# A change to a kernel

A Trainium2 kernel in raw Bass for eight cores. Each change is traced through the code before it is run; then its result is given, and at the end why.

## The inputs

From the reference program:

~~~python
D_MODEL = 1024
BATCH = 16
SEQ = 2048
DEPTH = 1
HEAD_DIM = 64
DIFF_HEADS = 4
DIFF_VDIM = 2 * HEAD_DIM
DIL_HEADS = 8
DIL_CONFIGS = ((128, 1), (512, 4), (2048, 16))
DIFF_WIDTH = DIFF_HEADS * DIFF_VDIM
DIL_WIDTH = DIL_HEADS * HEAD_DIM
MIX_WIDTH = DIFF_WIDTH + DIL_WIDTH
DIFF_QK_COLS = DIFF_HEADS * 2 * HEAD_DIM
IN_COLS = 2 * DIFF_QK_COLS + DIFF_WIDTH + 3 * DIL_WIDTH
D_FF = 2816
ROPE_THETA = 500000.0
ROPE_DIM = HEAD_DIM // 4
BLOCK = 128
EPS = 1e-5
def setup_inputs(seed: int = 0) -> dict:
    key = jax.random.key(seed)
    ks = jax.random.split(key, 20)
    f32 = jnp.float32
    def nrm(k, shape, scale):
        return jax.random.normal(k, shape, f32) * scale
    def gain(k, shape):
        return 1.0 + 0.02 * jax.random.normal(k, shape, f32)
    return {
        "x": jax.random.normal(ks[0], (BATCH, SEQ, D_MODEL), f32),
        "positions": jnp.broadcast_to(jnp.arange(SEQ, dtype=jnp.int32), (BATCH, SEQ)),
        "ffn1_norm": gain(ks[1], (DEPTH, D_MODEL)),
        "ffn1_gate": nrm(ks[2], (DEPTH, D_MODEL, D_FF), D_MODEL ** -0.5),
        "ffn1_up": nrm(ks[3], (DEPTH, D_MODEL, D_FF), D_MODEL ** -0.5),
        "ffn1_down": nrm(ks[4], (DEPTH, D_FF, D_MODEL), D_FF ** -0.5),
        "mix_norm": gain(ks[5], (DEPTH, D_MODEL)),
        "w_in": nrm(ks[6], (DEPTH, D_MODEL, IN_COLS), D_MODEL ** -0.5),
        "lambda_q1": nrm(ks[7], (DEPTH, HEAD_DIM), 0.1),
        "lambda_k1": nrm(ks[8], (DEPTH, HEAD_DIM), 0.1),
        "lambda_q2": nrm(ks[9], (DEPTH, HEAD_DIM), 0.1),
        "lambda_k2": nrm(ks[10], (DEPTH, HEAD_DIM), 0.1),
        "subln_gain": gain(ks[11], (DEPTH, DIFF_VDIM)),
        "w_out": nrm(ks[12], (DEPTH, MIX_WIDTH, D_MODEL), MIX_WIDTH ** -0.5),
        "ffn2_norm": gain(ks[13], (DEPTH, D_MODEL)),
        "ffn2_gate": nrm(ks[14], (DEPTH, D_MODEL, D_FF), D_MODEL ** -0.5),
        "ffn2_up": nrm(ks[15], (DEPTH, D_MODEL, D_FF), D_MODEL ** -0.5),
        "ffn2_down": nrm(ks[16], (DEPTH, D_FF, D_MODEL), D_FF ** -0.5),
        "final_norm": gain(ks[17], (D_MODEL,)),
    }
~~~

## The kernel

This version passes the check below. Parts that the changes do not touch are left out, as marked.

~~~python
import math
from contextlib import ExitStack
import numpy as np
import ml_dtypes
import concourse.bass as bass
import concourse.mybir as mybir
from concourse.bass_utils import run_bass_kernel_spmd
F32 = mybir.dt.float32
BF16 = mybir.dt.bfloat16
I32 = mybir.dt.int32
ALU = mybir.AluOpType
AF = mybir.ActivationFunctionType
AX = mybir.AxisListType
NCORES = 8
NSEQ = 2
D = 1024
S = 2048
DFF = 2816
NCH = DFF // 128
NT = S // 128
EPS = 1e-5
GROUPS = [range(0, 4), range(4, 8), range(8, 12), range(12, 16), range(16, 22)]
NG = len(GROUPS)
GROUP_OF = [g for g, grp in enumerate(GROUPS) for _ in grp]
NHEAD = 3
FFN_ORDER = [(c, tq) for tq in range(4) for c in range(NHEAD)] + [(c, tq) for c in range(NHEAD, NCH) for tq in range(4)]
FFN_POS = {ct: i for i, ct in enumerate(FFN_ORDER)}
NIT = len(FFN_ORDER)
LAMBDA_INIT = 0.8 - 0.6 * math.exp(-0.3 * 0)
PI = math.pi
PIC = 3.1415925
def ring_round(f, c, n):
    return f * len(range(c % n, NCH, n)) + c // n + 1
def ring_before(f, c, n):
    if c >= n:
        return f, c - n
    if f == 0:
        return None
    return f - 1, range(c % n, NCH, n)[-1]
NU = 8
PRE = 20
class Step:
    def __init__(self, u, kind, qt, m):
        self.u, self.kind, self.qt, self.m = u, kind, qt, m
        if kind == "A":
            self.jj = max(0, m - 4 * qt)
            self.width = 512 - 128 * self.jj
            self.masked = m >= 4 * qt
        else:
            self.blocks = dil_blocks(kind, qt)
            self.width = 128 * len(self.blocks)
            self.masked = True
        self.last = kind == "A" and m == 4 * qt + 3
def dil_blocks(kind, qt):
    if kind == "d1":
        return [(512 * qt + 128 * j, 512 * qt + 128 * j, 1, 4 * qt + j, j) for j in range(4)]
    if kind == "b1":
        return [(512 * qt + 128 * (j - 1), 512 * qt + 128 * j, 1, 4 * qt + j - 1, j) for j in range(4) if 4 * qt + j > 0]
    if kind == "d4":
        return [(512 * qt + r, 512 * qt + r, 4, 4 * qt + r, r) for r in range(4)]
    if kind == "b4":
        return [(512 * (qt - 1) + r, 512 * qt + r, 4, 4 * (qt - 1) + r, r) for r in range(4)]
    return [(4 * qt + r, 4 * qt + r, 16, 4 * qt + r, 4 * qt + r) for r in range(4)]
STEPS = []
# ... lines 65 to 75 left out
NS = len(STEPS)
LAG = 3
def running(flags):
    out = [0]
    for f in flags:
        out.append(out[-1] + int(f))
    return out
MASKS = running(st.masked for st in STEPS)
VALUES = running(st.kind != "d16" for st in STEPS)
TILE_OF = running(st.last for st in STEPS)
# ... lines 86 to 98 left out
FILL = fill_plan()
TURN = [None] * NS
USE_ITEM, USE_TURN, USES = {}, {}, []
# ... lines 102 to 118 left out
NUSE = len(USES)
ITEMS = running(w == "p" for w in USES)
TURNS = running(w == "t" for w in USES)
ROPE_AT = {UNIT0[0] + 20: 1}
for _u in range(1, NU - 1):
    ROPE_AT[UNIT0[_u] + (32 if _u < 4 else 13)] = _u + 1
def build_nc():
    nc = bass.Bass("TRN2", target_bir_lowering=False)
    es = ExitStack()
    def din(name, shape, dt=F32):
        return nc.dram_tensor(name, list(shape), dt, kind="ExternalInput").ap()
    x_in = din("x", [NSEQ, S, D])
    pos_in = din("positions", [NSEQ, S], I32)
    g_ffn1 = din("ffn1_norm", [1, D])
    w1g = din("ffn1_gate", [NCH, 128, D])
# ... lines 134 to 151 left out
    y_out = nc.dram_tensor("y", [NSEQ, S, D], F32, kind="ExternalOutput").ap()
    gains = (g_ffn1, g_mix, g_ffn2, g_fin)
    ffn_w = ((w1g, w1u, w1d), (w2g, w2u, w2d))
    def sb(name, shape, dt):
        return es.enter_context(nc.sbuf_tensor(name, list(shape), dt))
    x_sb = sb("x_sb", [128, NT, D], F32)
    hT = sb("hT", [128, 8, S], BF16)
    hb = sb("hb", [128, 2, D], BF16)
    junk = sb("junk", [128, D], BF16)
    ss = sb("ss", [128, 2, NT], F32)
    rstd = sb("rstd", [128, 2, NT], F32)
    ident = sb("ident", [128, 128], BF16)
    maskb = sb("maskb", [128, 256], BF16)
    onesb = sb("onesb", [128, 64], BF16)
    invf = sb("invf", [128, 2], F32)
    epsc = sb("epsc", [128, 1], F32)
    lamt = sb("lamt", [128, 4, 64], F32)
    lams = sb("lams", [128, 4], F32)
    neglam = sb("neglam", [128, 1], F32)
    gcol = sb("gcol", [128, 1], F32)
# ... lines 172 to 187 left out
    PT = U16[:, 0:4096].rearrange("p (s h t) -> p s h t", s=4, h=2)
# ... lines 189 to 194 left out
    QK = U16[:, 33824:42016].rearrange("p (s t) -> p s t", s=4)
    CS = U16[:, 42016:44064].rearrange("p (s t) -> p s t", s=2)
    RR = U16[:, 44064:46112].rearrange("p (s t) -> p s t", s=2)
    win = U16[:, 46112:52256].rearrange("p (s c f) -> p s c f", s=6, c=8)
    wout = [U16[:, 33824:37920].rearrange("p (s f) -> p s f", s=4), U16[:, 46112:50208].rearrange("p (s f) -> p s f", s=4)]
    gain_b = U16[:, 50208:52256].bitcast(F32)
    xst = U16[:, 46112:52256].bitcast(F32).rearrange("p (s f) -> p s f", s=3)
    vx = x_sb[:, 12:16, :].rearrange("p (s a) b -> p s (a b)", s=2).bitcast(BF16).rearrange("p s (d b c) -> p s d b c", d=2, b=16)
    V4, V16 = vx[:, :, 0], vx[:, :, 1]
    tmpj = junk[:].bitcast(F32).rearrange("p (j c) -> p j c", j=4)
    rt = hb[:].rearrange("p a b -> p (a b)").bitcast(F32).rearrange("p (a b) -> p a b", a=2)
    x_dram = nc.dram_tensor("x_spill", [4, 128, D], F32, kind="Internal").ap()
    v_dram = nc.dram_tensor("v_turn", [2, S, 128], BF16, kind="Internal").ap()
    pall = es.enter_context(nc.psum_tensor("pall", [128, 8, 512], F32))
    pb = [pall[:, i, :] for i in range(8)]
    pt = [[pb[i].bitcast(BF16) for i in two] for two in ((0, 1), (2, 3), (2, 3))]
    pt7 = pb[7].bitcast(BF16)
    pflat = pall[:].rearrange("p a b -> p (a b)")
    def sem(name):
        return es.enter_context(nc.semaphore(name))
    d_ident, d_xt = sem("d_ident"), [sem(f"d_xt{i}") for i in range(3)]
    d_const, d_lam, d_gain, d_wout = sem("d_const"), sem("d_lam"), sem("d_gain"), sem("d_wout")
    d_x = [sem(f"d_x{t}") for t in range(NT)]
    d_wg = [sem(f"d_wg{i}") for i in range(4)]
    d_wu = [sem(f"d_wu{i}") for i in range(4)]
    d_wd = [sem(f"d_wd{i}") for i in range(6)]
    d_pos = sem("d_pos")
    d_win = [sem(f"d_win{i}") for i in range(6)]
    d_out = [sem(f"d_out{i}") for i in range(4)]
    d_gain_f = sem("d_gain_f")
# ... lines 225 to 230 left out
    pe_u, pe_s, pe_av, pe_o = sem("pe_u"), sem("pe_s"), sem("pe_av"), sem("pe_o")
    act_sq, act_lg, act_rt, act_hT, act_silu = sem("act_sq"), sem("act_lg"), sem("act_rt"), sem("act_hT"), sem("act_silu")
    act_fsq, act_flg, act_frt = sem("act_fsq"), sem("act_flg"), sem("act_frt")
    act_lam, act_sin, act_e = sem("act_lam"), sem("act_sin"), sem("act_e")
    act_l4, act_r4, act_y, act_r = sem("act_l4"), sem("act_r4"), sem("act_y"), sem("act_r")
    act_pj = sem("act_pj")
    dve_init, dve_hb, dve_hT = sem("dve_init"), sem("dve_hb"), sem("dve_hT")
    dve_aT, dve_y, dve_rt, dve_o, dve_os = sem("dve_aT"), sem("dve_y"), sem("dve_rt"), sem("dve_o"), sem("dve_os")
    dve_one, dve_tt, dve_ro, dve_m = sem("dve_one"), sem("dve_tt"), sem("dve_ro"), sem("dve_m")
    dve_rd, dve_t, dve_q, dve_ss, dve_x = sem("dve_rd"), sem("dve_t"), sem("dve_q"), sem("dve_ss"), sem("dve_x")
    pool_an = sem("pool_an")
    def use_count(s, n):
        return s * NUSE + n + 1
    def item_made(s, u, k):
        return use_count(s, USE_ITEM[12 * u + k])
    def item_done(s, u, k):
        return s * ITEMS[NUSE] + ITEMS[USE_ITEM[12 * u + k] + 1]
    def wait_taken(e, s, n):
        if USES[n] == "p":
            e.wait_ge(act_pj, s * ITEMS[NUSE] + ITEMS[n + 1])
        else:
            e.wait_ge(dve_tt, s * TURNS[NUSE] + TURNS[n + 1])
    def values_done(s, i):
        return s * VALUES[NS] + VALUES[i + 1]
    def of_parity(s, u):
        return s * 4 + u // 2 + 1
    def dil_of_parity(s, u):
        return s * 2 + (u - 4) // 2 + 1
    GATHERS, SCATTERS = 20, 4
    block = es.enter_context(nc.Block())
    def sp_gain(e, tn):
        if tn > 0:
            e.wait_ge(dve_hb, 16 * tn)
        e.dma_start(out=gain_b if tn % 3 == 2 else gain_a, in_=gains[tn % 3].partition_broadcast(128)).then_inc(d_gain, 16)
    def sp_x(e, s, t):
        if s > 0:
            e.wait_ge(dve_os, 16 * (s - 1) + t + 1)
        e.dma_start(out=x_sb[:, t, :], in_=x_in[s, t * 128:(t + 1) * 128, :]).then_inc(d_x[t], 16)
    def sp_gather(e, s, u, qk):
        par = u % 2
        for hf in range(2):
            ts = slice(hf * 1024, (hf + 1) * 1024)
            r0 = 64 * hf + 32 * qk
            e.dma_start(out=RR[r0:r0 + 32, 0, :], in_=QK[48:80, 2 * par + qk, ts]).then_inc(d_ga[par], 16)
            for k in range(4):
                p0 = 48 + 8 * (k ^ 1)
                e.dma_start(out=RR[r0 + 8 * k:r0 + 8 * k + 8, 1, :],
                            in_=QK[p0:p0 + 8, 2 * par + qk, ts]).then_inc(d_ga[par], 16)
# ... lines 279 to 298 left out
                e.wait_ge(dve_hb, 16 * (3 * s + 2))
            if u >= 6:
                e.wait_ge(pe_av, values_done(s, UNIT0[u - 1] - 1))
            e.dma_start(out=V4[:, par].rearrange("p (m r) c -> p m (r c)", m=4),
                        in_=v_dram[par].rearrange("(m i r) c -> i m (r c)", m=4, r=4)).then_inc(d_vl[par], 16)
            e.dma_start(out=V16[:, par].rearrange("p b c -> p (b c)"),
                        in_=v_dram[par].rearrange("(i r) c -> i (r c)", r=16)).then_inc(d_vl[par], 16)
    @block.sync
    def _(e):
        sp_x(e, 0, 0)
        e.dma_start(out=ident[:], in_=c_ident).then_inc(d_ident, 16)
        sp_gain(e, 0)
        for t in range(1, 4):
            sp_x(e, 0, t)
        for a, b in ((maskb, c_mask), (invf, c_invf)):
            e.dma_start(out=a[:], in_=b).then_inc(d_const, 16)
        for i, lap in enumerate((lq1, lk1, lq2, lk2)):
            e.dma_start(out=lamt[:, i, :], in_=lap.partition_broadcast(128)).then_inc(d_lam, 16)
        e.dma_start(out=gcol[:], in_=subln.rearrange("o e -> e o")).then_inc(d_lam, 16)
        e.wait_ge(d_wu[NHEAD - 1], 16)
        for t in range(4, NT):
            sp_x(e, 0, t)
        for s in range(NSEQ):
            if s > 0:
                for k in range(4):
                    e.wait_ge(d_out[k], 16 * 4 * s)
            for hf in range(2):
                e.dma_start(out=posi[64 * hf:64 * hf + 64, :],
                            in_=pos_in[s, hf * 1024:(hf + 1) * 1024].partition_broadcast(64)).then_inc(d_pos, 16)
            sp_gain(e, 3 * s + 1)
            for b in range(12, 16):
                e.wait_ge(dve_y, ((2 * s + 1) * NG - 1) * 32 + 2 * b + 2)
                e.dma_start(out=x_dram[b - 12], in_=x_sb[:, b, :]).then_inc(d_xs, 16)
            for u in range(NU):
                sp_unit(e, s, u)
            e.wait_ge(pe_u, item_made(s, NU - 1, 11))
            sp_gain(e, 3 * s + 2)
            e.wait_ge(dve_ro, 6 * NU * (s + 1))
            e.dma_start(out=gain_f, in_=g_fin.partition_broadcast(128)).then_inc(d_gain_f, 16)
            for b in range(12, 16):
                e.wait_ge(pe_av, values_done(s, UNIT0[7 if b < 14 else 8] - 1))
                e.dma_start(out=x_sb[:, b, :], in_=x_dram[b - 12]).then_inc(d_xr[b - 12], 16)
            if s + 1 < NSEQ:
                sp_gain(e, 3 * s + 3)
                for t in range(NT):
                    if t >= 3:
                        e.wait_ge(dve_hb, 16 * (3 * s + 3) + t - 2)
                    e.dma_start(out=xst[:, t % 3, :], in_=x_in[s + 1, t * 128:(t + 1) * 128, :]).then_inc(d_xt[t % 3], 16)
            for t in range(NT):
                e.wait_ge(dve_os, 16 * s + t + 1)
                e.dma_start(out=y_out[s, t * 128:(t + 1) * 128, :], in_=ostage[:, t % 4, :]).then_inc(d_out[t % 4], 16)
                if s + 1 < NSEQ:
                    sp_x(e, s + 1, t)
        for k in range(4):
            e.wait_ge(d_out[k], 16 * 4 * NSEQ)
    def pool_gate_up(e, f, c):
        held = ring_before(f, c, 4)
        if held:
            e.wait_ge(pe_gate, held[0] * NIT + FFN_POS[held[1], 3] + 1)
        e.dma_start(out=wg_r[c % 4], in_=ffn_w[f % 2][0][c]).then_inc(d_wg[c % 4], 16)
        if held:
            e.wait_ge(pe_up, held[0] * NIT + FFN_POS[held[1], 3] + 1)
        e.dma_start(out=wu_r[c % 4], in_=ffn_w[f % 2][1][c]).then_inc(d_wu[c % 4], 16)
    def pool_down(e, f, c):
        held = ring_before(f, c, 6)
        if held:
            e.wait_ge(pe_down, (held[0] * NG + GROUP_OF[held[1]] + 1) * 32)
        e.dma_start(out=wd_r[:, c % 6], in_=ffn_w[f % 2][2][c * 128:(c + 1) * 128, :]).then_inc(d_wd[c % 6], 16)
    def pool_ffn_head(e, f):
        if f % 2:
            e.wait_ge(pe_av, VALUES[NS] * (f // 2 + 1))
        for c in range(NHEAD if f == 0 else NHEAD + 1):
            pool_gate_up(e, f, c)
    def pool_ffn_body(e, f):
        if f == 0:
            e.wait_ge(d_x[7], 16)
            pool_gate_up(e, f, NHEAD)
        for c in range(NHEAD):
            pool_down(e, f, c)
        for c in range(NHEAD, NCH):
            if c > NHEAD:
                pool_gate_up(e, f, c)
            pool_down(e, f, c)
    def pool_win(e, s, u):
        cols = (u, 4 + u, 8 + u) if u < 4 else (8 + u, 12 + u, 16 + u)
        for k, col in enumerate(cols):
            n = 3 * u + k
            if u >= 2:
                e.wait_ge(pe_u, item_made(s, u - 2, 4 * k + 3))
            e.dma_start(out=win[:, n % 6].rearrange("p c f -> p (c f)"), in_=w_in[col]).then_inc(d_win[n % 6], 16)
    def pool_scale(e, s, t):
        tg, k = 16 * s + t, t % 2
        e.wait_ge(act_r4, tg + 1)
        if t >= 2:
            e.wait_ge(pe_u, use_count(s, USE_TURN[t - 2]))
        e.tensor_tensor(out=an[:, k], in0=am[:, k], in1=rs4[:, k, :].unsqueeze(2).to_broadcast([128, 4, 128]),
                        op=ALU.mult).then_inc(pool_an, 1)
# ... lines 396 to 409 left out
    def _(e):
        pool_ffn_head(e, 0)
        for s in range(NSEQ):
            pool_ffn_body(e, 2 * s)
            pool_win(e, s, 0)
            pool_win(e, s, 1)
            pool_mixer(e, s)
            pool_ffn_head(e, 2 * s + 1)
            pool_ffn_body(e, 2 * s + 1)
            if s + 1 < NSEQ:
                pool_ffn_head(e, 2 * s + 2)
    def pe_turn(e, tn, t):
        k, i = t % 2, tn * 16 + t
        e.wait_ge(dve_hb, i + 1)
        if i == 0:
            e.wait_ge(d_ident, 16)
        if t >= 2:
            pe_hT_block(e, tn, t - 2)
        else:
            if tn % 3 == 2:
                e.wait_ge(act_e, NS * (tn // 3 + 1))
            elif tn % 3 == 1:
                e.wait_ge(dve_aT, (2 * (tn // 3) + 1) * NIT)
            elif tn > 0:
                e.wait_ge(act_silu, 2 * (tn // 3) * NIT)
        for dc in range(8):
            ins = e.transpose(pt[tn % 3][k][:, dc * 128:(dc + 1) * 128], hb[:, k, dc * 128:(dc + 1) * 128], ident[:])
        ins.then_inc(pe_tr, 1)
    def pe_hT_block(e, tn, t):
        if tn == 0:
            e.wait_ge(dve_hT, t + 1)
        else:
            e.wait_ge(act_hT, (tn - 1) * 16 + t + 1)
    def pe_gate_up(e, f, c, tq):
        it = f * NIT + FFN_POS[c, tq]
        k = it % 2
        ts = slice(tq * 512, (tq + 1) * 512)
        e.wait_ge(d_wg[c % 4], 16 * ring_round(f, c, 4))
        if it >= 2:
            e.wait_ge(act_silu, it - 1)
        for dc in range(8):
            ins = e.matmul(pb[k], lhsT=wg_r[c % 4][:, dc * 128:(dc + 1) * 128], rhs=hT[:, dc, ts], start=dc == 0, stop=dc == 7)
        ins.then_inc(pe_gate, 1)
        e.wait_ge(d_wu[c % 4], 16 * ring_round(f, c, 4))
        if it >= 2:
            e.wait_ge(dve_aT, it - 1)
        for dc in range(8):
            ins = e.matmul(pb[2 + k], lhsT=wu_r[c % 4][:, dc * 128:(dc + 1) * 128], rhs=hT[:, dc, ts], start=dc == 0, stop=dc == 7)
        ins.then_inc(pe_up, 1)
    def pe_y_block(e, f, g, b):
        grp = GROUPS[g]
        if b == 0:
            for cc in grp:
                e.wait_ge(d_wd[cc % 6], 16 * ring_round(f, cc, 6))
        if b % 4 == 0:
            e.wait_ge(dve_aT, f * NIT + max(FFN_POS[cc, b // 4] for cc in grp) + 1)
        for dh in range(2):
            yi = (f * NG + g) * 32 + b * 2 + dh
            if yi >= 4:
                e.wait_ge(dve_y, yi - 3)
            for cc in grp:
                ins = e.matmul(pb[4 + yi % 4], lhsT=aT[:, cc % 8, b * 128:(b + 1) * 128],
                               rhs=wd_r[:, cc % 6, dh * 512:(dh + 1) * 512], start=cc == grp[0], stop=cc == grp[-1])
            ins.then_inc(pe_down, 1)
    def pe_ffn_head(e, f, tn, turned):
        for tq in range(4):
            for t in range(max(turned, 4 * tq), 4 * tq + 4):
                if t == 4 * tq and tq > 0:
                    e.wait_ge(act_silu, f * NIT + FFN_POS[NHEAD - 1, tq - 1] + 1)
                pe_turn(e, tn, t)
            pe_hT_block(e, tn, 4 * tq + 3)
            if turned == NT and tq == 0:
                pe_hT_block(e, tn, NT - 1)
                if f % 2 == 1:
                    e.wait_ge(dve_o, 32 * (f // 2 + 1))
            for c in range(NHEAD):
                pe_gate_up(e, f, c, tq)
    def pe_ffn_body(e, f):
        for c in range(NHEAD, NCH):
            for tq in range(4):
                pe_gate_up(e, f, c, tq)
            g = GROUP_OF[c]
            if c == GROUPS[g][-1] and g < NG - 1:
                for b in range(NT):
                    pe_y_block(e, f, g, b)
    def pe_item(e, s, item):
# ... lines 496 to 498 left out
        w = (3 * u + kind) % 6
        bank = pb[4 + item % 4] if item < PRE else pb[7]
        if item == 0:
            e.wait_ge(dve_y, (2 * s + 1) * NG * 32)
# ... lines 503 to 508 left out
        if u == 0 and kind == 0:
            pe_hT_block(e, 3 * s + 1, 4 * idx + 3)
        if kind < 2:
            for dc in range(8):
                ins = e.matmul(bank, lhsT=win[:, w, dc, :], rhs=hT[:, dc, idx * 512:(idx + 1) * 512], start=dc == 0, stop=dc == 7)
        else:
            for b in range(4):
                t0 = idx * 512 + b * 128
                for dc in range(8):
                    ins = e.matmul(bank[:, b * 128:(b + 1) * 128], lhsT=hT[:, dc, t0:t0 + 128], rhs=win[:, w, dc, :],
                                   start=dc == 0, stop=dc == 7)
        ins.then_inc(pe_u, 1)
    def pe_turn_tile(e, s, t):
        wait_taken(e, s, USE_TURN[t] - 1)
        e.wait_ge(pool_an, 16 * s + t + 1)
        for j in range(4):
            ins = e.transpose(pt7[:, j * 128:(j + 1) * 128], an[:, t % 2, j, :], ident[:])
        ins.then_inc(pe_u, 1)
    def pe_scores(e, s, i):
        st = STEPS[i]
# ... lines 529 to 536 left out
        if st.kind == "A":
            q0 = st.qt * 512 + 128 * st.jj
            for c in range(2):
                ps = slice(64 * c, 64 * c + 64)
                ins = e.matmul(pb[2 * kp + c][:, 0:st.width], lhsT=Kt[ps, st.m * 128:(st.m + 1) * 128],
                               rhs=Qt[ps, q0:(st.qt + 1) * 512], start=True, stop=True)
        else:
            for n, (k0, q0, d, v, o) in enumerate(st.blocks):
                for h in range(2):
                    ps = slice(64 * h, 64 * h + 64)
                    ins = e.matmul(pb[2 * kp + h][:, 128 * n:128 * n + 128], lhsT=Kt[ps, k0:k0 + 127 * d + 1:d],
                                   rhs=Qt[ps, q0:q0 + 127 * d + 1:d], start=True, stop=True)
        ins.then_inc(pe_s, 1)
    def pe_values_diff(e, s, i):
        st = STEPS[i]
# ... lines 552 to 558 left out
        for j in range(st.jj, 4):
            for c in range(2):
                n = 2 * j + c
                if st.m == 0 and n % 3 == 0:
                    if t == 0:
                        wait_taken(e, s, PRE - 1)
                    else:
                        e.wait_ge(dve_q, 4 * (16 * s + t - 1) + 2 + n // 3)
                ins = e.matmul(pb[4 + n // 3][:, n % 3 * 129:n % 3 * 129 + 129],
                               lhsT=PT[:, slot, c, (j - st.jj) * 128:(j - st.jj + 1) * 128], rhs=V1[:, par, st.m, :],
                               start=st.m == 0 and n % 3 == 0, stop=False, skip_group_check=True)
        ins.then_inc(pe_av, 1)
    def pe_values_dil(e, s, i):
        st = STEPS[i]
        par, slot = st.u % 2, (s * NS + i) % 4
        t = 4 * (st.u - 4) + st.qt
        X, Y = pb[4 + 2 * (t % 2)], pb[5]
# ... lines 576 to 586 left out
        V = V1 if st.kind in ("d1", "b1") else V4
# ... lines 588 to 594 left out
        for h in range(2):
# ... lines 596 to 598 left out
            else:
                out, rhs = Y[hs, :].rearrange("p (i r) -> p r i", r=4), PT[:, slot, h, :].rearrange("p (r i) -> p r i", r=4)
            ins = e.matmul(out, lhsT=onesb[:], rhs=rhs, start=st.kind == "d1", stop=False, skip_group_check=True)
        if st.kind == "d1":
            q = slice(32 * st.qt, 32 * st.qt + 32)
# ... lines 604 to 608 left out
            for h in range(2):
                hs = slice(64 * h, 64 * h + 64)
                ins = e.matmul(Y[hs, :].rearrange("p (i r) -> p r i", r=16), lhsT=onesb[:],
                               rhs=PT16[:, h, :].rearrange("p (r i) -> p r i", r=16)[:, :, q],
                               start=False, stop=False, skip_group_check=True)
        ins.then_inc(pe_av, 1)
    def pe_mixer(e, s):
        for item in range(PRE):
# ... lines 617 to 630 left out
    def pe_out_block(e, s, b):
        if b == 0:
            e.wait_ge(d_wout, 128 * (s + 1))
            e.wait_ge(dve_tt, 16 * (s + 1))
            wait_taken(e, s, NUSE - 1)
            e.wait_ge(dve_x, 16 * (s + 1))
        for dh in range(2):
            yi = s * 32 + b * 2 + dh
            if b >= 2:
                e.wait_ge(dve_o, yi - 3)
            for j in range(8):
                ins = e.matmul(pb[4 + yi % 4], lhsT=mixT[:, j, b * 128:(b + 1) * 128],
                               rhs=wout[j // 4][:, j % 4, dh * 512:(dh + 1) * 512], start=j == 0, stop=j == 7)
            ins.then_inc(pe_o, 1)
    @block.tensor
    def _(e):
        e.wait_ge(dve_init, 1)
        for s in range(NSEQ):
            pe_ffn_head(e, 2 * s, 3 * s, 0 if s == 0 else NT)
            pe_ffn_body(e, 2 * s)
            for b in range(NT + 2):
                if b < NT:
                    pe_y_block(e, 2 * s, NG - 1, b)
                if b >= 2:
                    pe_turn(e, 3 * s + 1, b - 2)
            pe_mixer(e, s)
            for b in range(NT + 2):
                if b < NT:
                    pe_out_block(e, s, b)
                if b >= 2:
                    pe_turn(e, 3 * s + 2, b - 2)
            pe_ffn_head(e, 2 * s + 1, 3 * s + 2, NT)
            pe_ffn_body(e, 2 * s + 1)
            for b in range(NT + 1):
                if b < NT:
                    pe_y_block(e, 2 * s + 1, NG - 1, b)
                if s + 1 < NSEQ and b >= 1:
                    pe_turn(e, 3 * s + 3, b - 1)
    def act_square(e, tn, t):
        seq, w = divmod(tn, 3)
        i = tn * 16 + t
        src = x_sb[:, t, :]
        if w == 0 and seq == 0:
            e.wait_ge(d_x[t], 16)
        elif w == 0:
            src = xst[:, t % 3, :]
            e.wait_ge(d_xt[t % 3], 16 * ((seq - 1) * len(range(t % 3, NT, 3)) + t // 3 + 1))
        elif w == 1:
            e.wait_ge(dve_y, ((2 * seq + 1) * NG - 1) * 32 + 2 * t + 2)
        else:
            e.wait_ge(dve_o, seq * 32 + 2 * t + 2)
        if i >= 1:
            e.wait_ge(act_sq, i)
        if w == 2 and t == 0:
            e.wait_ge(dve_ss, 64 * (seq + 1))
        if tn > 0:
            e.wait_ge(act_lg, (tn - 1) * 16 + t + 1)
        e.activation(out=junk[:], in_=src, func=AF.Square, accum_out=ss[:, 0, t:t + 1]).then_inc(act_sq, 1)
    def act_root(e, tn, t, n):
        i = tn * 16 + t + n
        e.wait_ge(act_sq, i)
        if tn > 0:
            e.wait_ge(dve_hb, (tn - 1) * 16 + t + n)
        r = rstd[:, 0, t:t + n]
        e.activation(out=r, in_=ss[:, 0, t:t + n], func=AF.Ln, bias=epsc[:], scale=1.0 / D).then_inc(act_lg, n)
        e.wait_ge(act_lg, i)
        e.activation(out=r, in_=r, func=AF.Exp, scale=-0.5).then_inc(act_rt, n)
    def act_stat(e, tn, t):
        act_square(e, tn, t)
        act_root(e, tn, t, 1)
    def act_turn(e, tn, t):
        e.wait_ge(pe_tr, tn * 16 + t + 1)
        e.copy(out=hT[:, :, t * 128:(t + 1) * 128], in_=pt[tn % 3][t % 2].rearrange("p (c t) -> p c t", c=8)).then_inc(act_hT, 1)
    def act_final_square(e, s, t):
        i = 16 * s + t
        e.wait_ge(dve_y, (2 * s + 2) * NG * 32 - 32 + 2 * t + 2)
        if i >= 1:
            e.wait_ge(act_fsq, i)
        if t == 0:
            for k in range(2):
                e.wait_ge(d_sc[k], 64 * SCATTERS * (s + 1))
        if s > 0:
            e.wait_ge(act_flg, 16 * (s - 1) + t + 1)
        e.activation(out=junk_f, in_=x_sb[:, t, :], func=AF.Square, accum_out=ss[:, 1, t:t + 1]).then_inc(act_fsq, 1)
    def act_final_root(e, s, t, n):
        i = 16 * s + t + n
        r = rstd[:, 1, t:t + n]
        e.wait_ge(act_fsq, i)
        if s > 0:
            e.wait_ge(dve_os, 16 * (s - 1) + t + n)
        e.activation(out=r, in_=ss[:, 1, t:t + n], func=AF.Ln, bias=epsc[:], scale=1.0 / D).then_inc(act_flg, n)
        e.wait_ge(act_flg, i)
        e.activation(out=r, in_=r, func=AF.Exp, scale=-0.5).then_inc(act_frt, n)
    def act_sin_tile(e, s, ch, j):
        e.wait_ge(dve_rt, 20 * s + 10 * ch + (6 if j == 0 else 10))
        if s > 0 and ch == 0 and j == 0:
            e.wait_ge(dve_os, 16 * s)
            e.wait_ge(act_fsq, 16 * s)
        e.activation(out=CS[:, 1 - j, ch * 512:(ch + 1) * 512], in_=rope_r[:, 0, :], func=AF.Sin,
                     scale=invf[:, 1:2] if j == 0 else 1.0).then_inc(act_sin, 1)
    def act_ffn(e, f):
        for c, tq in FFN_ORDER:
            it = f * NIT + FFN_POS[c, tq]
            k = it % 2
            e.wait_ge(pe_gate, it + 1)
            if it >= 2:
                e.wait_ge(dve_aT, it - 1)
            e.activation(out=sg[:, k, :], in_=pb[k], func=AF.Silu).then_inc(act_silu, 1)
            if f == 0 and c == 0 and tq < 3:
                for t in range(4 * tq + 4, 4 * tq + 8):
                    act_square(e, 0, t)
                act_root(e, 0, 4 * tq + 4, 4)
            if f % 2 == 0 and f > 0 and FFN_POS[c, tq] < 12:
                q, r = divmod(FFN_POS[c, tq], 3)
                if r < 2:
                    act_final_square(e, f // 2 - 1, 4 * q + 2 * r)
                    act_final_square(e, f // 2 - 1, 4 * q + 2 * r + 1)
                else:
                    act_final_root(e, f // 2 - 1, 4 * q, 4)
            if f % 2 == 0 and 6 <= c < 8 and tq == 2:
                act_sin_tile(e, f // 2, c - 6, 0)
            if f % 2 == 0 and 7 <= c < 9 and tq == 0:
                act_sin_tile(e, f // 2, c - 7, 1)
    def act_exp(e, s, i):
        st = STEPS[i]
        g = s * NS + i
# ... lines 757 to 762 left out
        else:
            out = PT[:, g % 4, :, 0:st.width]
            if i >= 4:
                e.wait_ge(pe_av, values_done(s, i - 4))
        e.activation(out=out, in_=pall[:, 2 * kp:2 * kp + 2, 0:st.width], func=AF.Exp, scale=0.125).then_inc(act_e, 1)
    def act_rms(e, s, t):
        tg, k = 16 * s + t, t % 2
        e.wait_ge(dve_ss, 4 * (tg + 1))
        if tg >= 2:
            e.wait_ge(pool_an, tg - 1)
        e.activation(out=rs4[:, k, :], in_=ss4[:, k, :], func=AF.Ln, bias=epsc[:], scale=1.0 / 128).then_inc(act_l4, 1)
        e.wait_ge(act_l4, tg + 1)
        e.activation(out=rs4[:, k, :], in_=rs4[:, k, :], func=AF.Exp, scale=-0.5).then_inc(act_r4, 1)
    def act_den(e, s, i):
        t = 4 * (STEPS[i].u - 4) + STEPS[i].qt
        e.wait_ge(pe_av, values_done(s, i))
        if t >= 2:
            e.wait_ge(dve_x, 16 * s + t - 1)
        else:
            e.wait_ge(pool_an, 16 * (s + 1))
        e.activation(out=rb[:, t % 2, :], in_=pb[5], func=AF.Ln).then_inc(act_y, 1)
    def act_rec(e, s, i):
        t = 4 * (STEPS[i].u - 4) + STEPS[i].qt
        e.wait_ge(act_y, 16 * s + t + 1)
        e.activation(out=rb[:, t % 2, :], in_=rb[:, t % 2, :], func=AF.Exp, scale=-1.0).then_inc(act_r, 1)
    def act_item(e, s, n):
        u, k = divmod(n, 12)
        kind, idx = divmod(k, 4)
        bank = pb[4 + n % 4] if n < PRE else pb[7]
        e.wait_ge(pe_u, item_made(s, u, k))
        if kind < 2:
            e.copy(out=QK[:, 2 * (u % 2) + kind, idx * 512:(idx + 1) * 512], in_=bank).then_inc(act_pj, 1)
        else:
            e.copy(out=V1[:, u % 2, 4 * idx:4 * idx + 4, 0:128], in_=bank.rearrange("p (b c) -> p b c", b=4)).then_inc(act_pj, 1)
    def act_mixer(e, s):
        for item in range(PRE):
# ... lines 799 to 802 left out
                act_den(e, s, i - LAG - 1)
            if i < NS:
                act_exp(e, s, i)
            if ends:
                act_rec(e, s, i - LAG - 1)
            if i < NS and FILL[i] is not None:
                act_item(e, s, FILL[i])
            if i >= 6 and STEPS[i - 6].kind == "A" and STEPS[i - 6].last:
                act_rms(e, s, 4 * STEPS[i - 6].u + STEPS[i - 6].qt)
    @block.scalar
    def _(e):
        e.wait_ge(dve_init, 1)
        for t in range(4):
            act_stat(e, 0, t)
        e.wait_ge(dve_init, 3)
        e.activation(out=lams[:, 2:4], in_=lams[:, 0:2], func=AF.Exp).then_inc(act_lam, 1)
        for s in range(NSEQ):
            act_ffn(e, 2 * s)
            for b in range(NT + 2):
                if b < NT:
                    act_stat(e, 3 * s + 1, b)
                if b >= 2:
                    act_turn(e, 3 * s + 1, b - 2)
            act_mixer(e, s)
            for b in range(NT + 2):
                if b < NT:
                    act_stat(e, 3 * s + 2, b)
                if b >= 2:
                    act_turn(e, 3 * s + 2, b - 2)
            act_ffn(e, 2 * s + 1)
            if s + 1 < NSEQ:
                for b in range(NT + 2):
                    if b < NT:
                        act_stat(e, 3 * s + 3, b)
                    if b >= 2:
                        act_turn(e, 3 * s + 3, b - 2)
            else:
                for b in range(NT):
                    act_final_square(e, s, b)
                    act_final_root(e, s, b, 1)
    def dve_norm_block(e, tn, t):
        k, i = t % 2, tn * 16 + t
        e.wait_ge(act_rt, i + 1)
        if t == 0:
            e.wait_ge(d_gain, 16 * (tn + 1))
        if t >= 2:
            e.wait_ge(pe_tr, i - 1)
        src = xst[:, t % 3, :] if tn % 3 == 0 and tn > 0 else x_sb[:, t, :]
        e.scalar_tensor_tensor(out=hb[:, k, :], in0=src, scalar=rstd[:, 0, t:t + 1],
                               in1=gain_b if tn % 3 == 2 else gain_a,
                               op0=ALU.mult, op1=ALU.mult).then_inc(dve_hb, 1)
    def dve_turn(e, tn, t):
        e.wait_ge(pe_tr, tn * 16 + t + 1)
        e.tensor_copy(out=hT[:, :, t * 128:(t + 1) * 128],
                      in_=pt[tn % 3][t % 2].rearrange("p (c t) -> p c t", c=8)).then_inc(dve_hT, 1)
    def dve_y_block(e, f, g, b):
        for dh in range(2):
            yi = (f * NG + g) * 32 + b * 2 + dh
            xs = x_sb[:, b, dh * 512:(dh + 1) * 512]
            e.wait_ge(pe_down, yi + 1)
            if yi >= 32:
                e.wait_ge(dve_y, yi - 31)
            if f % 2 == 0 and g == 0:
                e.wait_ge(d_x[b], 16 * (f // 2 + 1))
            e.scalar_tensor_tensor(out=xs, in0=pb[4 + yi % 4], scalar=0.5, in1=xs, op0=ALU.mult, op1=ALU.add).then_inc(dve_y, 1)
    def dve_gate(e, f, c, tq):
        it = f * NIT + FFN_POS[c, tq]
        k = it % 2
        e.wait_ge(act_silu, it + 1)
        e.wait_ge(pe_up, it + 1)
        if c >= 8:
            e.wait_ge(pe_down, (f * NG + GROUP_OF[c - 8]) * 32 + 8 * (tq + 1))
        e.tensor_tensor(out=aT[:, c % 8, tq * 512:(tq + 1) * 512], in0=sg[:, k, :], in1=pb[2 + k], op=ALU.mult).then_inc(dve_aT, 1)
    def dve_final(e, s, t):
        e.wait_ge(act_frt, 16 * s + t + 1)
        if t == 0:
            e.wait_ge(d_gain_f, 16 * (s + 1))
        if t >= 4:
            e.wait_ge(d_out[t % 4], 16 * (4 * s + t // 4))
        e.scalar_tensor_tensor(out=ostage[:, t % 4, :], in0=x_sb[:, t, :], scalar=rstd[:, 1, t:t + 1], in1=gain_f,
                               op0=ALU.mult, op1=ALU.mult).then_inc(dve_os, 1)
    def dve_final_part(e, f, it):
        q, r = divmod(it - 3, 3)
        if f % 2 == 0 and f > 0 and 0 <= q < 4 and r < 2:
            dve_final(e, f // 2 - 1, 4 * q + 2 * r)
            dve_final(e, f // 2 - 1, 4 * q + 2 * r + 1)
    def dve_ffn_head(e, f, tn, turned):
        for tq in range(4):
            for t in range(max(turned, 4 * tq), 4 * tq + 5):
                if t < min(NT, 4 * tq + 4):
                    dve_norm_block(e, tn, t)
                if t > max(turned, 4 * tq):
                    dve_turn(e, tn, t - 1)
            if f == 0 and tq == 0:
                dve_lambda(e)
            for c in range(NHEAD):
                dve_gate(e, f, c, tq)
                dve_final_part(e, f, FFN_POS[c, tq])
    def dve_ffn_body(e, f):
        for c in range(NHEAD, NCH):
            for tq in range(4):
                dve_gate(e, f, c, tq)
                dve_final_part(e, f, FFN_POS[c, tq])
                if f % 2 == 0 and 6 <= c < 8:
                    dve_table(e, f // 2, c - 6, tq)
            g = GROUP_OF[c]
            if c == GROUPS[g][-1] and g < NG - 1:
                for b in range(NT):
                    dve_y_block(e, f, g, b)
# ... lines 912 to 937 left out
    def dve_wrap(e, n):
        r_, m_ = rope_r[:, 0, :], rope_r[:, 1, :]
        e.wait_ge(dve_rt, n)
        e.tensor_scalar(out=m_, in0=r_, scalar1=PIC, scalar2=-2 * PI, op0=ALU.is_gt, op1=ALU.mult).then_inc(dve_rt, 1)
        e.wait_ge(dve_rt, n + 1)
        e.tensor_tensor(out=r_, in0=r_, in1=m_, op=ALU.add).then_inc(dve_rt, 1)
        e.wait_ge(dve_rt, n + 2)
        e.tensor_scalar(out=r_, in0=r_, scalar1=-PIC, scalar2=PIC, op0=ALU.max, op1=ALU.min).then_inc(dve_rt, 1)
    def dve_turned(e, s, t):
        h, tq = divmod(t, 4)
        e.wait_ge(pe_u, use_count(s, USE_TURN[t]))
        e.tensor_scalar(out=mixT[:, h, tq * 512:(tq + 1) * 512], in0=pt7[:, 0:512], scalar1=gcol[:, 0:1], scalar2=None,
                        op0=ALU.mult).then_inc(dve_tt, 1)
# ... lines 951 to 965 left out
    def dve_mask(e, s, i):
        st = STEPS[i]
        e.wait_ge(act_e, s * NS + i + 1)
        nb = 1 if st.kind == "A" else len(st.blocks)
        if st.kind == "d16":
            v = PT16[:, :, 512 * st.qt:512 * (st.qt + 1)]
        else:
            v = PT[:, (s * NS + i) % 4, :, 0:128 * nb]
        v = v.rearrange("p h (n q) -> p h n q", q=128)
        mk = maskb[:, 128:256] if st.kind in ("b1", "b4") else maskb[:, 0:128]
        e.tensor_tensor(out=v, in0=v, in1=mk.unsqueeze(1).unsqueeze(1).to_broadcast([128, 2, nb, 128]),
                        op=ALU.mult).then_inc(dve_m, 1)
# ... lines 978 to 985 left out
        def sums(n):
            return 2048 + 512 * (n // 3) + 129 * (n % 3)
# ... lines 988 to 1010 left out
    def dve_div(e, s, i):
        st = STEPS[i]
        t = 4 * (st.u - 4) + st.qt
        e.wait_ge(act_r, 16 * s + t + 1)
        e.tensor_tensor(out=mixT[:, st.u, st.qt * 512:(st.qt + 1) * 512], in0=pb[4 + 2 * (t % 2)], in1=rb[:, t % 2, :],
                        op=ALU.mult).then_inc(dve_x, 1)
    def dve_mixer(e, s):
# ... lines 1018 to 1031 left out
    def dve_out_block(e, s, b):
        for dh in range(2):
            yi = s * 32 + b * 2 + dh
            xs = x_sb[:, b, dh * 512:(dh + 1) * 512]
            e.wait_ge(pe_o, yi + 1)
            if b >= 12:
                e.wait_ge(d_xr[b - 12], 16 * (s + 1))
            e.tensor_tensor(out=xs, in0=pb[4 + yi % 4], in1=xs, op=ALU.add).then_inc(dve_o, 1)
    def dve_lambda(e):
        e.wait_ge(d_lam, 80)
        e.tensor_tensor(out=lamt[:, 0, :], in0=lamt[:, 0, :], in1=lamt[:, 1, :], op=ALU.mult)
        e.tensor_tensor(out=lamt[:, 2, :], in0=lamt[:, 2, :], in1=lamt[:, 3, :], op=ALU.mult)
        e.tensor_scalar(out=gcol[:], in0=gcol[:], scalar1=1.0 - LAMBDA_INIT, scalar2=None, op0=ALU.mult).then_inc(dve_init, 1)
        e.wait_ge(dve_init, 2)
        e.reduce_sum(out=lams[:, 0:1], in_=lamt[:, 0, :], axis=AX.X)
        e.reduce_sum(out=lams[:, 1:2], in_=lamt[:, 2, :], axis=AX.X).then_inc(dve_init, 1)
        e.wait_ge(act_lam, 1)
        e.tensor_tensor(out=lams[:, 0:1], in0=lams[:, 3:4], in1=lams[:, 2:3], op=ALU.subtract).then_inc(dve_init, 1)
        e.wait_ge(dve_init, 4)
        e.tensor_scalar(out=neglam[:], in0=lams[:, 0:1], scalar1=-LAMBDA_INIT, scalar2=None, op0=ALU.add).then_inc(dve_init, 1)
        e.wait_ge(dve_init, 5)
    @block.vector
    def _(e):
        e.memset(onesb[:], 1.0)
        e.memset(epsc[:], EPS).then_inc(dve_init, 1)
        for s in range(NSEQ):
            dve_ffn_head(e, 2 * s, 3 * s, 0 if s == 0 else NT)
            dve_ffn_body(e, 2 * s)
            for b in range(NT + 1):
                if b < NT:
                    dve_y_block(e, 2 * s, NG - 1, b)
                if b >= 1:
                    dve_norm_block(e, 3 * s + 1, b - 1)
            dve_mixer(e, s)
            for b in range(NT + 1):
                if b < NT:
                    dve_out_block(e, s, b)
                if b >= 1:
                    dve_norm_block(e, 3 * s + 2, b - 1)
            dve_ffn_head(e, 2 * s + 1, 3 * s + 2, NT)
            dve_ffn_body(e, 2 * s + 1)
            for b in range(NT):
                dve_y_block(e, 2 * s + 1, NG - 1, b)
                if s + 1 < NSEQ:
                    dve_norm_block(e, 3 * s + 3, b)
                elif b >= 1:
                    dve_final(e, s, b - 1)
            if s + 1 == NSEQ:
                dve_final(e, s, NT - 1)
    es.close()
    return nc
def make_consts():
    invf = np.zeros((128, 2), np.float32)
    inv = np.exp(-math.log(500000.0) * np.arange(8, dtype=np.float32) * 2.0 / 16).astype(np.float32)
# ... lines 1086 to 1098 left out
def make_in_maps(inputs):
# ... lines 1100 to 1120 left out
    for c in range(NCORES):
        m = dict(w)
        m.update(consts)
        m["x"] = np.ascontiguousarray(x[c * NSEQ:(c + 1) * NSEQ])
        m["positions"] = np.ascontiguousarray(pos[c * NSEQ:(c + 1) * NSEQ])
        maps.append(m)
    return maps
def kernel(**inputs):
    nc = build_nc()
    maps = make_in_maps(inputs)
    res = run_bass_kernel_spmd(nc, maps, core_ids=list(range(NCORES)))
    return np.concatenate([np.asarray(r["y"]) for r in res.results], axis=0).astype(np.float32)
~~~

## The check

Each version is built for the chip and then run in the instruction-level simulator with its race detector on. The run must end, and the outputs must be finite and agree with the reference within bounds. A version can fail by a data race, a semaphore race, a deadlock, NaN or inf, wrong values, a read of memory that it has not written, or a refusal by the build. The simulator fills memory that was never written with NaN and refuses most reads of bytes that still belong to an earlier tile.

## Change 1, to the kernel above

~~~diff
--- before.py
+++ after.py
@@ -19,7 +19,7 @@
 NCH = DFF // 128
 NT = S // 128
 EPS = 1e-5
-GROUPS = [range(0, 4), range(4, 8), range(8, 12), range(12, 16), range(16, 22)]
+GROUPS = [range(0, 6), range(6, 10), range(10, 16), range(16, 22)]
 NG = len(GROUPS)
 GROUP_OF = [g for g, grp in enumerate(GROUPS) for _ in grp]
 NHEAD = 3
@@ -207,7 +207,7 @@
     v_dram = nc.dram_tensor("v_turn", [2, S, 128], BF16, kind="Internal").ap()
     pall = es.enter_context(nc.psum_tensor("pall", [128, 8, 512], F32))
     pb = [pall[:, i, :] for i in range(8)]
-    pt = [[pb[i].bitcast(BF16) for i in two] for two in ((0, 1), (2, 3), (2, 3))]
+    pt = [[pb[i].bitcast(BF16) for i in two] for two in ((4, 5), (2, 3), (2, 3), (0, 1), (2, 3), (2, 3))]
     pt7 = pb[7].bitcast(BF16)
     pflat = pall[:].rearrange("p a b -> p (a b)")
     def sem(name):
@@ -310,14 +310,14 @@
         sp_gain(e, 0)
         for t in range(1, 4):
             sp_x(e, 0, t)
+        e.wait_ge(d_wu[NHEAD - 2], 16)
+        for t in range(4, NT):
+            sp_x(e, 0, t)
         for a, b in ((maskb, c_mask), (invf, c_invf)):
             e.dma_start(out=a[:], in_=b).then_inc(d_const, 16)
         for i, lap in enumerate((lq1, lk1, lq2, lk2)):
             e.dma_start(out=lamt[:, i, :], in_=lap.partition_broadcast(128)).then_inc(d_lam, 16)
         e.dma_start(out=gcol[:], in_=subln.rearrange("o e -> e o")).then_inc(d_lam, 16)
-        e.wait_ge(d_wu[NHEAD - 1], 16)
-        for t in range(4, NT):
-            sp_x(e, 0, t)
         for s in range(NSEQ):
             if s > 0:
                 for k in range(4):
@@ -347,7 +347,10 @@
             for t in range(NT):
                 e.wait_ge(dve_os, 16 * s + t + 1)
                 e.dma_start(out=y_out[s, t * 128:(t + 1) * 128, :], in_=ostage[:, t % 4, :]).then_inc(d_out[t % 4], 16)
-                if s + 1 < NSEQ:
+                if s + 1 < NSEQ and t >= 8:
+                    sp_x(e, s + 1, t - 8)
+            if s + 1 < NSEQ:
+                for t in range(8, NT):
                     sp_x(e, s + 1, t)
         for k in range(4):
             e.wait_ge(d_out[k], 16 * 4 * NSEQ)
@@ -367,12 +370,15 @@
     def pool_ffn_head(e, f):
         if f % 2:
             e.wait_ge(pe_av, VALUES[NS] * (f // 2 + 1))
+        if f == 0:
+            e.wait_ge(d_x[2], 16)
         for c in range(NHEAD if f == 0 else NHEAD + 1):
             pool_gate_up(e, f, c)
     def pool_ffn_body(e, f):
         if f == 0:
-            e.wait_ge(d_x[7], 16)
+            e.wait_ge(d_x[11], 16)
             pool_gate_up(e, f, NHEAD)
+            e.wait_ge(d_x[NT - 1], 16)
         for c in range(NHEAD):
             pool_down(e, f, c)
         for c in range(NHEAD, NCH):
@@ -433,7 +439,7 @@
             elif tn > 0:
                 e.wait_ge(act_silu, 2 * (tn // 3) * NIT)
         for dc in range(8):
-            ins = e.transpose(pt[tn % 3][k][:, dc * 128:(dc + 1) * 128], hb[:, k, dc * 128:(dc + 1) * 128], ident[:])
+            ins = e.transpose(pt[tn][k][:, dc * 128:(dc + 1) * 128], hb[:, k, dc * 128:(dc + 1) * 128], ident[:])
         ins.then_inc(pe_tr, 1)
     def pe_hT_block(e, tn, t):
         if tn == 0:
@@ -471,14 +477,20 @@
                 ins = e.matmul(pb[4 + yi % 4], lhsT=aT[:, cc % 8, b * 128:(b + 1) * 128],
                                rhs=wd_r[:, cc % 6, dh * 512:(dh + 1) * 512], start=cc == grp[0], stop=cc == grp[-1])
             ins.then_inc(pe_down, 1)
-    def pe_ffn_head(e, f, tn, turned):
+    def pe_first_head(e):
         for tq in range(4):
-            for t in range(max(turned, 4 * tq), 4 * tq + 4):
-                if t == 4 * tq and tq > 0:
-                    e.wait_ge(act_silu, f * NIT + FFN_POS[NHEAD - 1, tq - 1] + 1)
-                pe_turn(e, tn, t)
-            pe_hT_block(e, tn, 4 * tq + 3)
-            if turned == NT and tq == 0:
+            if tq < 3:
+                for t in range(4 * tq, 4 * tq + 4):
+                    pe_turn(e, 0, t)
+            pe_hT_block(e, 0, 4 * tq + 3)
+            for c in range(NHEAD):
+                pe_gate_up(e, 0, c, tq)
+                if tq == 2:
+                    for t in ((12,), (13, 14), (15,))[c]:
+                        pe_turn(e, 0, t)
+    def pe_ffn_head(e, f, tn):
+        for tq in range(4):
+            if tq == 0:
                 pe_hT_block(e, tn, NT - 1)
                 if f % 2 == 1:
                     e.wait_ge(dve_o, 32 * (f // 2 + 1))
@@ -646,7 +658,10 @@
     def _(e):
         e.wait_ge(dve_init, 1)
         for s in range(NSEQ):
-            pe_ffn_head(e, 2 * s, 3 * s, 0 if s == 0 else NT)
+            if s == 0:
+                pe_first_head(e)
+            else:
+                pe_ffn_head(e, 2 * s, 3 * s)
             pe_ffn_body(e, 2 * s)
             for b in range(NT + 2):
                 if b < NT:
@@ -659,7 +674,7 @@
                     pe_out_block(e, s, b)
                 if b >= 2:
                     pe_turn(e, 3 * s + 2, b - 2)
-            pe_ffn_head(e, 2 * s + 1, 3 * s + 2, NT)
+            pe_ffn_head(e, 2 * s + 1, 3 * s + 2)
             pe_ffn_body(e, 2 * s + 1)
             for b in range(NT + 1):
                 if b < NT:
@@ -700,7 +715,7 @@
         act_root(e, tn, t, 1)
     def act_turn(e, tn, t):
         e.wait_ge(pe_tr, tn * 16 + t + 1)
-        e.copy(out=hT[:, :, t * 128:(t + 1) * 128], in_=pt[tn % 3][t % 2].rearrange("p (c t) -> p c t", c=8)).then_inc(act_hT, 1)
+        e.copy(out=hT[:, :, t * 128:(t + 1) * 128], in_=pt[tn][t % 2].rearrange("p (c t) -> p c t", c=8)).then_inc(act_hT, 1)
     def act_final_square(e, s, t):
         i = 16 * s + t
         e.wait_ge(dve_y, (2 * s + 2) * NG * 32 - 32 + 2 * t + 2)
@@ -736,10 +751,14 @@
             if it >= 2:
                 e.wait_ge(dve_aT, it - 1)
             e.activation(out=sg[:, k, :], in_=pb[k], func=AF.Silu).then_inc(act_silu, 1)
-            if f == 0 and c == 0 and tq < 3:
-                for t in range(4 * tq + 4, 4 * tq + 8):
+            if f == 0 and (c, tq) in ((2, 0), (0, 1), (2, 1)):
+                t0 = 4 + 4 * ((2, 0), (0, 1), (2, 1)).index((c, tq))
+                for t in range(t0, t0 + 4):
                     act_square(e, 0, t)
-                act_root(e, 0, 4 * tq + 4, 4)
+                act_root(e, 0, t0, 4)
+            if f == 0 and (c, tq) == (NHEAD - 1, 3):
+                e.wait_ge(dve_init, 3)
+                e.activation(out=lams[:, 2:4], in_=lams[:, 0:2], func=AF.Exp).then_inc(act_lam, 1)
             if f % 2 == 0 and f > 0 and FFN_POS[c, tq] < 12:
                 q, r = divmod(FFN_POS[c, tq], 3)
                 if r < 2:
@@ -814,8 +833,6 @@
         e.wait_ge(dve_init, 1)
         for t in range(4):
             act_stat(e, 0, t)
-        e.wait_ge(dve_init, 3)
-        e.activation(out=lams[:, 2:4], in_=lams[:, 0:2], func=AF.Exp).then_inc(act_lam, 1)
         for s in range(NSEQ):
             act_ffn(e, 2 * s)
             for b in range(NT + 2):
@@ -854,7 +871,7 @@
     def dve_turn(e, tn, t):
         e.wait_ge(pe_tr, tn * 16 + t + 1)
         e.tensor_copy(out=hT[:, :, t * 128:(t + 1) * 128],
-                      in_=pt[tn % 3][t % 2].rearrange("p (c t) -> p c t", c=8)).then_inc(dve_hT, 1)
+                      in_=pt[tn][t % 2].rearrange("p (c t) -> p c t", c=8)).then_inc(dve_hT, 1)
     def dve_y_block(e, f, g, b):
         for dh in range(2):
             yi = (f * NG + g) * 32 + b * 2 + dh
@@ -886,15 +903,44 @@
         if f % 2 == 0 and f > 0 and 0 <= q < 4 and r < 2:
             dve_final(e, f // 2 - 1, 4 * q + 2 * r)
             dve_final(e, f // 2 - 1, 4 * q + 2 * r + 1)
-    def dve_ffn_head(e, f, tn, turned):
+    def dve_first_head(e):
+        for t in range(5):
+            if t < 4:
+                dve_norm_block(e, 0, t)
+            if t > 0:
+                dve_turn(e, 0, t - 1)
+        for c in range(NHEAD):
+            dve_gate(e, 0, c, 0)
+        for t in range(4, 9):
+            if t < 8:
+                dve_norm_block(e, 0, t)
+            if t > 4:
+                dve_turn(e, 0, t - 1)
+        dve_gate(e, 0, 0, 1)
+        dve_norm_block(e, 0, 8)
+        dve_norm_block(e, 0, 9)
+        dve_gate(e, 0, 1, 1)
+        dve_gate(e, 0, 2, 1)
+        for t in range(8, 12):
+            dve_turn(e, 0, t)
+            if t < 10:
+                dve_norm_block(e, 0, t + 2)
+        dve_norm_block(e, 0, 12)
+        dve_gate(e, 0, 0, 2)
+        dve_norm_block(e, 0, 13)
+        dve_turn(e, 0, 12)
+        dve_norm_block(e, 0, 14)
+        dve_gate(e, 0, 1, 2)
+        dve_turn(e, 0, 13)
+        dve_norm_block(e, 0, 15)
+        dve_turn(e, 0, 14)
+        dve_gate(e, 0, 2, 2)
+        dve_turn(e, 0, 15)
+        for c in range(NHEAD):
+            dve_gate(e, 0, c, 3)
+        dve_lambda(e)
+    def dve_ffn_head(e, f):
         for tq in range(4):
-            for t in range(max(turned, 4 * tq), 4 * tq + 5):
-                if t < min(NT, 4 * tq + 4):
-                    dve_norm_block(e, tn, t)
-                if t > max(turned, 4 * tq):
-                    dve_turn(e, tn, t - 1)
-            if f == 0 and tq == 0:
-                dve_lambda(e)
             for c in range(NHEAD):
                 dve_gate(e, f, c, tq)
                 dve_final_part(e, f, FFN_POS[c, tq])
@@ -1055,7 +1101,10 @@
         e.memset(onesb[:], 1.0)
         e.memset(epsc[:], EPS).then_inc(dve_init, 1)
         for s in range(NSEQ):
-            dve_ffn_head(e, 2 * s, 3 * s, 0 if s == 0 else NT)
+            if s == 0:
+                dve_first_head(e)
+            else:
+                dve_ffn_head(e, 2 * s)
             dve_ffn_body(e, 2 * s)
             for b in range(NT + 1):
                 if b < NT:
@@ -1068,7 +1117,7 @@
                     dve_out_block(e, s, b)
                 if b >= 1:
                     dve_norm_block(e, 3 * s + 2, b - 1)
-            dve_ffn_head(e, 2 * s + 1, 3 * s + 2, NT)
+            dve_ffn_head(e, 2 * s + 1)
             dve_ffn_body(e, 2 * s + 1)
             for b in range(NT):
                 dve_y_block(e, 2 * s + 1, NG - 1, b)
~~~

### Trace

1. Hunks in order.
 - `GROUPS`: five groups become four (0-5, 6-9, 10-15, 16-21). `NG` is 4 and `GROUP_OF` changes. Touched: `wd_r` ring (6 slots), `aT` ring (8 slots), all `pe_down` and `dve_y` counts.
 - `pt`: six rows indexed by `tn`. Row 0 moves to banks 4,5; rows 1 to 5 keep the banks that `tn % 3` gave.
 - SP start: `x` tiles 4-15 now wait for `d_wu[1]` and precede the constants and lambda vectors.
 - SP end: sequence 1's `x` loads 0-7 go out at t = 8..15, and 8-15 after the loop.
 - Pool: new waits on `d_x[2]`, `d_x[11]` and `d_x[15]`.
 - PE: `pe_first_head` added, `pe_ffn_head` trimmed.
 - ACT: squares for tn 0 follow the silus of (2,0), (0,1) and (2,1); the lambda Exp follows (2,3).
 - DVE: `dve_first_head` is a hand-ordered list; `dve_ffn_head` trimmed; `dve_lambda` at the end of the head.

2. `wd_r` ring, six slots, a group now holding all six. Can Pool and PE block each other? For f=0, `pool_down` of c=6 has `ring_before` = (0,0), so it waits `pe_down` >= 32. PE reaches group 0's y blocks after gate/up of c=5, needing `d_wd` rounds for 0..5. Pool has issued those before c=6. c=10 and c=11 hold 4 and 5 (group 0); c=12..15 hold 6..9 (group 1, wait 64), run after c=9. c=16 holds 10, group 2, wait 96; PE runs that after c=15, whose weights are already issued. f=1 c=0 holds (0,18), wait (0+3+1)*32 = 128, the end of f=0. c=4 holds 16 and c=5 holds 17, also group 3. Every wait is on work earlier in PE order, so there is no cycle.

3. `aT` ring, eight slots. `dve_gate` for c >= 8 waits `(f * NG + GROUP_OF[c - 8]) * 32 + 8 * (tq + 1)`.
 - c=8: group 0, tq 0 waits 8, i.e. y blocks b 0..3.
 - c=13 frees chunk 5 of group 0; c=14..17 free 6..9 of group 1; c=18..21 free 10..13 of group 2, whose y blocks follow c=15.
 Is c=6 or 7 of the next FFN overwriting something live? Slots 6,7 last held 14,15 of group 2, read before group 3. Slots 0-5 held 16-21, whose `pe_down` DVE has already waited for in its own y blocks. Closed.

4. Counts with `NG` = 4. f=0's last group spans yi 96..127. `act_square` for w==1 waits (4-1)*32+2t+2 = 98 at t=0, the two halves of block 0. `pe_item` waits 128. `act_final_square` for s=0 waits 256-32+2t+2 = 226, and f=1's last group starts at (4+3)*32 = 224. All agree. `dve_y_block`'s `yi - 31` names the same block in the previous group.

5. PSUM banks 4,5 for tn=0. Each transpose tile is 1024 bf16, one 2 KiB bank. Gate and up use banks 0-3, so removal of the `act_silu` wait between turns leaves no shared bank. Reuse of a bank by tile t waits `pe_hT_block(e, tn, t - 2)`, i.e. `dve_hT` >= t-1. Does yi=0, writing bank 4 with no `dve_y` wait, meet a pending DVE read? PE executed `pe_hT_block(e, 0, 15)` at tq=3, which waits `dve_hT` >= 16, all sixteen copies. The Trainium skill says that two engines on one bank and quadrant at once collide; this wait separates them. tn=3 still takes banks 0,1 behind `act_silu` >= 2*88 = 176. tn reaches 5, and row 5 exists.

6. The hand-written order, PE against DVE.
 - tq 0: turns 0-3 alternate with norms 0-3; `dve_turn` 3 gives `dve_hT` 4; gates 0..2 follow.
 - tq 1: norm 4 needs `act_rt` 5. ACT runs squares 4-7 after silu (2,0), whose `dve_aT` >= 1 is met by gate 0. No cycle.
 - Gate (0,1), then norms 8,9: norm 9 waits `pe_tr` >= 8, met after PE turn 7. `act_rt` 9 comes after silu (0,1). Gates (1,1) and (2,1): PE (2,1), it=5, needs `dve_aT` >= 4, given by gate (0,1).
 - PE turn 10 waits `dve_hb` 11 and `dve_hT` 9: DVE does turn 8 (`pe_tr` 9), then norm 10 (`pe_tr` 9). Turn 11 is alike. `act_rt` 13 for norm 12 follows silu (2,1).
 - PE (0,2), it=6, needs `dve_aT` 5; six exist. PE turn 12 needs `dve_hb` 13, issued before gate (0,2).
 - DVE norm 13 (`pe_tr` 12), turn 12 (13), norm 14 (13), gate (1,2) needing `pe_up` 8; PE (1,2) needs only `dve_aT` 6.
 - PE turn 13 needs `dve_hb` 14 and `dve_hT` 12; turn 14 needs 15 and 13. All precede gate (1,2). DVE turn 13 (`pe_tr` 14), norm 15 (14), turn 14 (15). PE (2,2), it=8, needs `dve_aT` 7. PE turn 15 needs `dve_hb` 16 and `dve_hT` 14. DVE turn 15 then supplies `dve_hT` 16.
 Both lists interlock to the end. The `hb` slot is covered by `pe_tr` >= t-1 in each norm.

7. Lambda. Can ACT and DVE block? ACT waits `dve_init` 3 after silu (2,3), it=11. DVE's last head gate waits `act_silu` 12, already given, then reaches `dve_lambda` and raises 2 and 3; ACT raises `act_lam`, and DVE raises 4 and 5. `d_lam` has five DMAs, 80. `neglam` and `gcol` are first needed in the mixer, later on the same DVE queue after the wait for 5. Closed.

8. Start-up DMA waits. Pool waits `d_x[2]`, which SP issues before its own wait on `d_wu[1]`; Pool then issues c=0..2, releasing SP. `d_x[11]` and `d_x[15]` follow. Could another increment meet these? `d_wu[1]` rises again only at c=5, behind PE reading chunk 1 for tq=3, which needs the tiles SP loads after its wait. The second `d_x` round is behind `dve_os`. No ambiguity. The d_const reader is in partly left out code; the increments are still 32 in total and only their issue is later.

9. Late `x` loads. `sp_x(e, 1, t-8)` waits `dve_os` >= t-7, already passed at that trip. `dve_final` needs `d_out`, which SP's loop gives without waiting on the new loads. `dve_y_block` of f=2 needs `d_x[b]` 32 after c=5, while all finals end by position 13, i.e. (3,1). So the loads finish without a cycle. tn=3 reads `xst`, so the deferred tiles are not read early.

10. Trimmed `pe_ffn_head`. The removed per-tq `pe_hT_block` waits are all at or below `pe_hT_block(e, tn, NT - 1)` at tq=0, and the `dve_o` wait stays. `dve_ffn_head` dropped only branches that were empty for `turned == NT`.

11. `dve_table` and the Sin tiles hang on c=6..8 gates and `dve_rt`. With the y blocks moved from after c=7 to after c=9, DVE still issues table (7,3) before gate (8,0), and ACT's Sin sits after silu (8,0). The table body is partly left out; its printed placement holds.

12. Forecast: no fault found. The riskiest new access is bank 4/5 shared by the first transposes and group 0's y matmuls; `pe_hT_block(e, 0, 4 * tq + 3)` at tq=3 closes it. The interleaved head completes by hand, and a pass is expected, with residual doubt from the left-out table and mixer lines.

Verdict before the run: it passes the check (chance of passing: 88 in 100).

### Result

The version passed the check. It also gave the right result on a Trainium2 chip.

## Why change 1 passed

A near version deadlocked:

~~~text
DeadlockException: Deadlock detected!
simulate(): machine quiescent with 5 timeline(s) still parked — deadlock:
  Core 0: DVE waits for ACT, ACT waits for DVE.
  Core 0: DVE is stuck at I-29044 (EventSemaphore, just before kernel.py:1095): act_lam (Sem179) is 0 and must be >= 1. ACT I-24699 (Activation, kernel.py:761) would add 1, but comes 9 instructions after I-24690, where ACT is stuck.
  Core 0: ACT is stuck at I-24690 (EventSemaphore, just before kernel.py:753): dve_aT (Sem190) is 12 and must be >= 13. DVE I-29051 (TensorTensor, kernel.py:892) would add 1, but comes 7 instructions after I-29044, where DVE is stuck; 339 more instructions would add to it.
[cut]
~~~

From that version to this one:

~~~diff
--- before.py
+++ after.py
@@ -208,5 +208,5 @@
     pall = es.enter_context(nc.psum_tensor("pall", [128, 8, 512], F32))
     pb = [pall[:, i, :] for i in range(8)]
-    pt = [[pb[i].bitcast(BF16) for i in two] for two in ((4, 5), (2, 3), (2, 3))]
+    pt = [[pb[i].bitcast(BF16) for i in two] for two in ((4, 5), (2, 3), (2, 3), (0, 1), (2, 3), (2, 3))]
     pt7 = pb[7].bitcast(BF16)
     pflat = pall[:].rearrange("p a b -> p (a b)")
@@ -440,5 +440,5 @@
                 e.wait_ge(act_silu, 2 * (tn // 3) * NIT)
         for dc in range(8):
-            ins = e.transpose(pt[tn % 3][k][:, dc * 128:(dc + 1) * 128], hb[:, k, dc * 128:(dc + 1) * 128], ident[:])
+            ins = e.transpose(pt[tn][k][:, dc * 128:(dc + 1) * 128], hb[:, k, dc * 128:(dc + 1) * 128], ident[:])
         ins.then_inc(pe_tr, 1)
     def pe_hT_block(e, tn, t):
@@ -716,5 +716,5 @@
     def act_turn(e, tn, t):
         e.wait_ge(pe_tr, tn * 16 + t + 1)
-        e.copy(out=hT[:, :, t * 128:(t + 1) * 128], in_=pt[tn % 3][t % 2].rearrange("p (c t) -> p c t", c=8)).then_inc(act_hT, 1)
+        e.copy(out=hT[:, :, t * 128:(t + 1) * 128], in_=pt[tn][t % 2].rearrange("p (c t) -> p c t", c=8)).then_inc(act_hT, 1)
     def act_final_square(e, s, t):
         i = 16 * s + t
@@ -757,5 +757,5 @@
                     act_square(e, 0, t)
                 act_root(e, 0, t0, 4)
-            if f == 0 and (c, tq) == (NHEAD + 1, 0):
+            if f == 0 and (c, tq) == (NHEAD - 1, 3):
                 e.wait_ge(dve_init, 3)
                 e.activation(out=lams[:, 2:4], in_=lams[:, 0:2], func=AF.Exp).then_inc(act_lam, 1)
@@ -872,5 +872,5 @@
         e.wait_ge(pe_tr, tn * 16 + t + 1)
         e.tensor_copy(out=hT[:, :, t * 128:(t + 1) * 128],
-                      in_=pt[tn % 3][t % 2].rearrange("p (c t) -> p c t", c=8)).then_inc(dve_hT, 1)
+                      in_=pt[tn][t % 2].rearrange("p (c t) -> p c t", c=8)).then_inc(dve_hT, 1)
     def dve_y_block(e, f, g, b):
         for dh in range(2):
~~~

The weak spot is the lambda exchange inside the new head. `dve_lambda(e)` stands after all 12 head gates. It stops at `e.wait_ge(act_lam, 1)`, so no later gate on DVE can add to `dve_aT` until ACT runs the Exp. ACT must therefore reach the Exp needing no more than 12 `dve_aT` counts.

It does: `if f == 0 and (c, tq) == (NHEAD - 1, 3):` names position 11, whose silu waits only `dve_aT` >= 10. Its `act_silu` count of 12 lets DVE finish gate 12, enter `dve_lambda` and raise `dve_init` to 3, which ACT awaits before the Exp.

The near version had `(NHEAD + 1, 0)`, position 16. Before it, the silu of position 14, (3,2), waits `dve_aT` >= 13. The message shows exactly this: `dve_aT` "is 12 and must be >= 13", DVE parked with `act_lam` at 0, and the Exp 9 instructions further on in ACT. The next gate sits 7 instructions behind DVE's wait.

The rule comes from the code and the message: each engine's stream is in order, and a wait must not need a count that is issued behind the other engine's matching wait. The skill page on PSUM also gives ScalarE and VectorE queues as strict FIFO.

The trace in hindsight. The forecast was right. Step 7 decided it: ACT waits `dve_init` 3 "after silu (2,3), it=11", while the last head gate needs `act_silu` 12, "already given". Recounted, (2,3) is position 11, `it + 1` is 12, and the silu needs `dve_aT` 10.



Step 7 did not say how late the Exp could go; positions 12 and 13 need `dve_aT` 11 and 12, and position 14 needs 13.

Step 11 rested on the partly left out `dve_table`, and step 8 left the `d_const` reader to code not printed. The passing run shows no fault there, and the chip run gave the right result. Step 5's bank separation and step 6's hand interlock held too.

To carry over. When an exchange between two in-order engines is moved inside a counted pipeline, compare the count that each engine needs to reach its side with the count the other has issued before its own wait.
